# A change to a kernel

A Trainium2 kernel in raw Bass. Each change is traced through the code before it is run; then its result is given, and at the end why.

## The inputs

From the reference program:

~~~python
D_MODEL = 1024
BATCH = 1
SEQ = 512
DEPTH = 2
N_A_LAYERS = DEPTH // 2
N_B_LAYERS = DEPTH - N_A_LAYERS
A_HEADS = 16
A_HEAD_DIM = D_MODEL // A_HEADS
A_QKV_WIDTH = 3 * A_HEADS * A_HEAD_DIM
Q_BLOCK = 128
B_GROUPS = ((128, 1), (512, 4), (2048, 16))
B_N_GROUPS = len(B_GROUPS)
B_HEADS_PER_GROUP = 8
B_HEAD_DIM = 64
B_WINDOW_STEPS = 128
B_Q_WIDTH = B_N_GROUPS * B_HEADS_PER_GROUP * B_HEAD_DIM
B_OUT_WIDTH = B_HEADS_PER_GROUP * B_HEAD_DIM
B_KV_WIDTH = 2 * B_Q_WIDTH
ALIBI_TOTAL_HEADS = B_N_GROUPS * B_HEADS_PER_GROUP
D_FF = 2816
CONV_WIDTH = 3
RMS_EPS = 1e-6
CHUNK = 64
N_EVEN = (DEPTH + 1) // 2
N_ODD = DEPTH // 2
EPS = 1e-6
ROPE_THETA = 10000.0
GM_GROUPS = 4
GM_GROUP_DIM = 128
GM_WIDTH = GM_GROUPS * GM_GROUP_DIM
GM_BLOCK = 128
MLA_HEADS = 8
MLA_Q_RANK = 384
MLA_KV_RANK = 256
MLA_NOPE = 64
MLA_ROPE = 32
MLA_V = 64
MLA_QK = MLA_NOPE + MLA_ROPE
ATTN_BLOCK = 128
EVEN_IN = 2 * GM_WIDTH + MLA_Q_RANK + MLA_KV_RANK + MLA_ROPE
RET_HEADS = 4
def setup_inputs(seed=0):
    out = dict(first_inputs(seed))
    for name, value in second_inputs(seed + 1).items():
        if name != "x":
            out[name + "_2"] = value
    return out
def setup_inputs(seed=0):
    import zlib
    import numpy as np
    out = dict(_drawn_inputs(seed))
    spreads = {}
    factors = {'mla_q_a_norm_2': 4.993,
     'mla_kv_a_norm_2': 3.434,
     'mla_q_norm_2': 4.904,
     'mla_k_norm_2': 5.011,
     'gm_v_norm_2': 3.221,
     'gm_b_s_2': 2.843,
     'ret_out_norm_2': 3.09}
    for name, (base, spread) in spreads.items():
        noise = np.random.default_rng([zlib.crc32(name.encode()), seed]).standard_normal(out[name].shape)
        drawn = base * np.exp(spread * noise) if base else spread * noise
        out[name] = __import__('jax').numpy.asarray(drawn.astype(out[name].dtype))
    for name, factor in factors.items():
        out[name] = (out[name] * factor).astype(out[name].dtype)
    return out
~~~

## The kernel

This version passes the check below. Parts that the changes do not touch are left out, as marked.

~~~python
from contextlib import ExitStack
import numpy as np
import concourse.bass as bass
from concourse import mybir
F32 = mybir.dt.float32
F32R = mybir.dt.float32r
BF16 = mybir.dt.bfloat16
U16 = mybir.dt.uint16
ALU = mybir.AluOpType
ACT = mybir.ActivationFunctionType
AX = mybir.AxisListType.X
S = 512
D = 1024
EPS = 1e-6
NEG = -1.0e38
# ... lines 16 to 18 left out
NSQ = 2
# ... lines 20 to 32 left out
    def __init__(self, key, matrix, K, groups, k0=0):
        self.key, self.matrix, self.K, self.k0 = key, matrix, K, k0
        self.groups = [list(g) for g in groups]
        self.first = 0
# ... lines 37 to 39 left out
        self.first = first
# ... lines 41 to 85 left out
class Signal:
    def __init__(self, sem, step=1):
        self.sem, self.step, self.n, self.value, self.known = sem, step, 0, {}, False
    def __call__(self, *events):
# ... lines 90 to 93 left out
        return self.sem, self.step
    def __getitem__(self, event):
        if not self.known:
            return self.sem, 0
        return self.sem, self.value[event]
    def again(self):
        self.n, self.known = 0, True
class Queue:
    def __init__(self, e):
        self.e, self.met = e, {}
    def wait_ge(self, sem, value):
        if value > self.met.get(id(sem), 0):
            self.met[id(sem)] = value
            self.e.wait_ge(sem, value)
# ... lines 108 to 112 left out
class Tiles:
    def __init__(self, nc):
        self.nc = nc
    def sb(self, scope, name, shape, dt=F32):
        return scope.enter_context(self.nc.sbuf_tensor("m_" + name, shape, dt))
    def ring(self, scope, name, n, shape, dt=F32):
        return [self.sb(scope, f"{name}{i}", shape, dt) for i in range(n)]
class Job:
    def __init__(self, n, par, h, segs):
        self.n, self.par, self.h, self.segs = n, par, h, segs
        self.width = sum(s["n"] for s in segs)
class Unit:
    def __init__(self, n, p, part, parts, jobs, g=0):
        self.n, self.p, self.part, self.jobs, self.g = n, p, part, jobs, g
        self.first, self.final = part == 0, part == parts - 1
def causal_units(pairs):
    units, nj = [], 0
    for p in range(pairs):
        for part, qbs in enumerate([(0, 1), (2,), (3,)]):
            jobs = []
            for par in range(2):
                segs, c0 = [], 0
# ... lines 135 to 142 left out
def dilated_units():
    units, nj = [], 0
    for p in range(4):
        for g in range(3):
            lots = [[(0, 1), (2, 3)], [(0, 1, 2, 3)], [(0, 1, 2, 3)]][g]
            for part, blks in enumerate(lots):
                jobs = []
                for par in range(2):
                    segs, c0 = [], 0
# ... lines 152 to 171 left out
def build(nc, a):
    ST, NCH = stages()
    ctx = ExitStack()
    with ctx:
        tl = Tiles(nc)
        sb, ring = tl.sb, tl.ring
        def sem(name, step=1):
            s = Signal(ctx.enter_context(nc.semaphore(name)), step)
            signals.append(s)
            return s
        signals = []
        ps = [ctx.enter_context(nc.psum_tensor(f"ps{i}", [128, 512], F32)) for i in range(8)]
# ... lines 184 to 187 left out
        cf = sb(ctx, "cf", [128, NCOL])
        ident = sb(ctx, "ident", [128, 128])
        identb = sb(ctx, "identb", [128, 128], BF16)
        maskb = sb(ctx, "maskb", [128, 2, 128], BF16)
        ones = sb(ctx, "ones", [128, 128])
        rbs = ring(ctx, "rb", 2, [128, S])
        diag = sb(ctx, "diag", [128, S])
        sqs = ring(ctx, "sq", NSQ, [128, S])
# ... lines 196 to 202 stand in the diff
            A_v = sb(c, "A_v", [128, 4, 1024])
            A_c3 = sb(c, "A_c3", [128, S], BF16)
            A_sel = sb(c, "A_sel", [128, 16, 128], BF16)
# ... lines 206 to 212 stand in the diff
        F_act, F_u, F_t, F_v = [], [], [], []
        for i in range(4):
            with ExitStack() as c:
                F_act.append(sb(c, f"F{i}act", [128, 11, 2, S], F32R))
                F_u.append(ring(c, f"F{i}u", 4, [128, S + 2]))
                F_t.append(ring(c, f"F{i}t", 4, [128, S]))
                F_v.append(ring(c, f"F{i}v", 2, [128, S]))
                if i == 1:
                    F_sum = sb(c, "F_sum", [128, S])
        with ExitStack() as c:
            B_q = sb(c, "B_q", [128, 12, S])
            B_v = sb(c, "B_v", [128, 4, 1536])
            B_stat = sb(c, "B_stat", [128, 4, 2, 2, 8])
            B_nat = sb(c, "B_nat", [128, 4, 3, 2, 8])
            B_top = sb(c, "B_top", [128, 4, 3, 8])
            B_rcr = sb(c, "B_rcr", [128, 16])
# ... lines 229 to 235 stand in the diff
        B_rows = qsum
        B_a3, B_pc = diag[:, :].bitcast(BF16)[:, 0:512], diag[:, :].bitcast(BF16)[:, 512:896].rearrange("p (n c) -> p n c", n=4)
        B_selp = [sqs[i][:, 0:384].bitcast(BF16).rearrange("p (n s) -> p n s", n=6) for i in range(2)]
        B_share, B_rest = (sqs[i][:, 384:480].rearrange("p (n g h) -> p n g h", n=4, g=3) for i in range(2))
        with ExitStack() as c:
# ... lines 241 to 245 left out
            with ExitStack() as c2:
# ... lines 247 to 255 left out
                E_sqk = ring(c2, "E_sqk", 2, [128, S])
                E_rb = ring(c2, "E_rb", 2, [128, S])
                E_rc = ring(c2, "E_rc", 2, [128, 8])
                E_gst = sb(c2, "E_gst", [128, 4, 12])
            with ExitStack() as c2:
                E_P = ring(c2, "E_P", 6, [128, S])
                E_PT = ring(c2, "E_PT", 3, [128, S])
                E_st = ring(c2, "E_st", 6, [128, 16])
# ... lines 264 to 270 stand in the diff
                    O_cs = sb(c2, "O_cs", [128, 2, S])
                    O_t = ring(c2, "O_t", 4, [128, S])
                O_D = sb(c1, "O_D", [128, 4, S])
                O_at = ring(c1, "O_at", 8, [128, S])
                O_h = ring(c1, "O_h", 2, [128, S])
            O_go = sb(c, "O_go", [128, 8, 2, S], F32R)
            O_u = ring(c, "O_u", 4, [128, S])
        first_squares = A_P + A_PT[0:1]
        A_units, B_units, E_units = causal_units(8), dilated_units(), causal_units(4)
# ... lines 280 to 284 left out
        def rb(nm):
            return rbs[NORMS[nm] % 2]
# ... lines 287 to 291 left out
        def bank(*key):
            return ps[bank_of.get(key, 0)]
        d_cf, d_id, d_idb, d_mk = (sem(f"d_{n}", 16) for n in ("cf", "id", "idb", "mk"))
        d_x = [sem(f"d_x{i}", 16) for i in range(4)]
        d_w = [sem(f"d_w{i}", 16) for i in range(NRAW)]
        d_sel, d_selE = (sem(f"d_{n}", 16) for n in ("sel", "selE"))
        d_selp = [sem(f"d_selp{i}", 16) for i in range(2)]
        d_bias = [sem(f"d_bias{g}", 16) for g in range(2)]
        d_gmw, d_gmb, d_oneh, d_rope = (sem(f"d_{n}", 16) for n in ("gmw", "gmb", "oneh", "rope"))
        d_ropeo, d_decay, d_out = (sem(f"d_{n}", 16) for n in ("ropeo", "decay", "out"))
        s_mm, s_stat, s_row, s_score, s_turn, s_pv = (sem(f"s_{n}") for n in ("mm", "stat", "row", "score", "turn", "pv"))
        s_sums, s_gate, s_tok, s_stats, s_back, s_alpha, s_spread, s_scale = (
            sem(f"s_{n}") for n in ("sums", "gate", "tok", "stats", "back", "alpha", "spread", "scale"))
        s_hi, s_xhi, s_sq, s_root, s_rowc = (sem(f"s_{n}") for n in ("hi", "xhi", "sq", "root", "rowc"))
        s_conv, s_silu, s_ahi, s_aev, s_soft, s_exp, s_pt, s_ohi = (
            sem(f"s_{n}") for n in ("conv", "silu", "ahi", "aev", "soft", "exp", "pt", "ohi"))
        s_lo, s_xlo, s_x, s_col, s_diag = (sem(f"s_{n}") for n in ("lo", "xlo", "x", "col", "diag"))
# ... lines 309 to 315 stand in the diff
            taken = {}
            def take(kind, *key):
                ids = dict(main=(0, 1, 2, 3, 4, 5), side=(6, 7), turn=(4, 5), score=(0, 1, 2, 3), out=(6, 7),
                           osc=(0, 1), opv=(2, 3, 4, 5))[kind]
                n = taken[kind] = taken.get(kind, -1) + 1
# ... lines 321 to 329 left out
            def project(s, half, ready, evacuated, hooks={}):
                at = s.first
                for g in s.groups:
                    own = {m: take("main", s.key, m) for m in g}
                    for k in range(s.K):
                        for m in g:
                            w, o = weights(at // CT), at % CT * 128
                            q.wait_ge(*ready(k))
                            if k == 0:
                                q.wait_ge(*free[own[m]])
# ... lines 340 to 352 left out
            def project_rows(s, half, ready, evacuated, fourths=lambda ci: False):
                at = s.first
                for ci, g in enumerate(s.groups):
                    own = [take("main", s.key, ci, tb) for tb in range(4)]
                    for k in range(s.K):
                        w, o = weights(at // CT), at % CT * 128
                        q.wait_ge(*ready(k))
                        for tb in range(4):
                            t = slice(tb, S, 4) if fourths(ci) else slice(128 * tb, 128 * tb + 128)
                            if k == 0:
                                q.wait_ge(*free[own[tb]])
# ... lines 364 to 374 left out
            def stat(nm, tile, summed):
                def hook():
                    b = take("side", "stat", nm)
                    q.wait_ge(*free[b])
# ... lines 379 to 388 left out
            def row(nm):
                def hook():
                    b = take("side", "row", nm)
                    q.wait_ge(*free[b])
                    q.wait_ge(*s_diag[nm])
                    e.matmul(ps[b][:, :], ones[:, :], diag[:, :], start=True, stop=True).then_inc(*s_row(nm))
# ... lines 395 to 401 left out
                return {13: [xstat(nm)], 19: [row(nm)]}
            def attention(pre, units, spec):
                P, PT = spec["P"], spec["PT"]
                def scores(u):
# ... lines 406 to 423 stand in the diff
                        q.wait_ge(*s_prob[pre, j.n])
                        q.wait_ge(*free[b])
                        for o in range(0, j.width, 128):
                            i = e.transpose(ps[b][:, o:o + 128], P[j.n % 6][:, o:o + 128], ident[:, :])
                        i.then_inc(*s_turn((pre, j.n)))
                        free[b] = s_pt[pre, j.n]
                def weighted(u):
                    if u.first:
# ... lines 432 to 434 left out
                    if u.first:
                        q.wait_ge(*free[b])
                    q.wait_ge(*spec["vready"])
                    lists = [[(j, s["c0"] + 128 * i, kb, s, i == 0, i == len(s["kbs"]) - 1) for s in j.segs
                              for i, kb in enumerate(s["kbs"])] for j in u.jobs]
                    for n in range(max(len(l) for l in lists)):
                        for l in lists:
                            if n < len(l):
                                j, c0, kb, s, first, final = l[n]
# ... lines 444 to 460 left out
                pass
            q.wait_ge(*s_ones["ones"])
            project(ST["ain"], xhalf, lambda k: s_xlo["mix0", k],
                    lambda m: s_step["forget", 0] if m == 24 else s_ev["ain", m],
# ... lines 465 to 476 stand in the diff
                evacuated=lambda u: s_olo["A", u.p]))
            project(ST["aout"], xhalf, lambda k: s_olo["A", k], lambda m: s_x["aout", m])
            def ffn(key, nm, hooks):
                act = F_act[int(key[1])]
                plain = key in ("f2", "f3")
                for h in range(2):
                    up, dn = ST[f"{key}.up{h}"], ST[f"{key}.dn{h}"]
                    project(up, xhalf, lambda k: s_xlo[nm, k], lambda m: s_ev[up.key, m], hooks if h == 0 else {})
# ... lines 485 to 489 left out
            q.wait_ge(*free[b])
            q.wait_ge(*s_rowc["mix1"])
            for n in range(4):
                i = e.matmul(ps[b][:, n:n + 1], rb("mix1")[0:1, n:S:4], ones[0:1, 0:1], start=True, stop=True)
            i.then_inc(*s_tok("tok"))
            free[b] = s_aev["tok"]
            project_rows(ST["bv"], xhalf, lambda k: s_xlo["kvn", k], lambda ci, tb: s_aev["bv", ci, tb],
# ... lines 497 to 504 stand in the diff
                q.wait_ge(*s_exp["B", B_units[4 * p + 3].jobs[-1].n])
                q.wait_ge(*s_zero["B"])
                for r in range(4):
                    i = e.transpose(ps[b][0:32, 128 * r:128 * r + 128], B_stat[:, r, :, :, :].rearrange("p g w h -> p (g w h)"),
                                    ident[:, :])
                i.then_inc(*s_stats(p))
                free[b] = s_soft["rows", p]
            def B_back(p, kind):
                b = take(kind, "back", p)
                q.wait_ge(*free[b])
# ... lines 515 to 519 left out
            def B_alpha(p, kind):
                b = take(kind, "alpha", p)
                q.wait_ge(*free[b])
                q.wait_ge(*s_step["pieces", "B", p])
# ... lines 524 to 527 left out
            def B_spread(p, g, kind):
                b = take(kind, "spread", p, g)
                q.wait_ge(*free[b])
# ... lines 531 to 535 left out
            def B_among(i):
                for p in range(4):
# ... lines 538 to 542 left out
                    if n == 5:
                        B_alpha(p, "turn")
                    if n in (6, 7) and p < 3:
                        B_spread(p, 0 if n == 6 else 2, "turn")
                        if n == 6:
# ... lines 548 to 557 stand in the diff
            def B_last(g):
                return lambda: B_spread(3, g, "side")
            project(ST["bout"], xhalf, lambda k: s_xlo["bmix", k], lambda m: s_x["bout", m],
                    {4: [lambda: B_alpha(3, "side")], 6: [B_last(0), B_last(1)], 8: [B_last(2)]})
            ffn("f1", "ffn1", after_outproj("ffn1"))
# ... lines 563 to 568 left out
            def sums(tile, h, squared):
                def hook():
# ... lines 571 to 573 left out
                    if n == 0:
                        q.wait_ge(*free[b])
# ... lines 576 to 590 left out
            for g in range(4):
                b = take("main", "gate", g)
                q.wait_ge(*free[b])
                q.wait_ge(*s_zero["wt"])
# ... lines 595 to 602 left out
            def E_scale(h):
                for name in ("q", "k"):
                    b = take("turn", "scale", name, h)
                    q.wait_ge(*free[b])
                    q.wait_ge(*s_step["r3"])
                    q.wait_ge(*d_selE["sel"])
# ... lines 609 to 617 left out
            attention("E", E_units, dict(
                P=E_P, PT=E_PT, before=E_before, among=nothing, vready=s_aev["ev", 0, 3],
                ready=lambda u, j: [s_step["scale", "q", j.h], s_step["scale", "k", j.h]],
                q=lambda u, j, s: E_q[0:96, j.h, 128 * s["qb"]:128 * s["qb"] + 128],
                k=lambda u, j, s: E_k[0:96, j.h, 0:s["n"]],
                more=lambda j, s: [(s["n"] - 128, 128, identb[:, :], maskb[:, 1, :])],
# ... lines 624 to 629 left out
            def O_scores(h):
                for kb in range(4):
                    n = S - 128 * kb
                    b = take("osc", "osc", h, kb)
                    q.wait_ge(*free[b])
                    for kk in range(2):
                        q.wait_ge(*s_step["rot", 2 * h + kk])
                        q.wait_ge(*s_step["rot", 8 + 2 * h + kk])
                        i = e.matmul(ps[b][:, 0:n], O_qk[:, 8 + 2 * h + kk, 128 * kb:128 * kb + 128],
                                     O_qk[:, 2 * h + kk, 128 * kb:S], start=kk == 0, stop=kk == 1)
                    i.then_inc(*s_score(("O", h, kb)))
                    free[b] = s_prob["O", h, kb]
            def O_weighted(h):
                own = [take("opv", "opv", h, n) for n in range(4)]
                q.wait_ge(*s_aev["ov", 3, 3])
                for kb in range(4):
                    q.wait_ge(*s_prob["O", h, kb])
                    for n in range(4):
                        if kb == 0:
                            q.wait_ge(*free[own[n]])
# ... lines 650 to 672 left out
        def vector_program(e):
# ... lines 674 to 692 left out
            def add_square(nm, k):
# ... lines 694 to 699 left out
                e.tensor_tensor(gather[:, :], gather[:, :], sqs[SQ[nm, k] % NSQ][:, :], ALU.add).then_inc(*s_acc((nm, k)))
# ... lines 701 to 716 left out
            def residual(s, m, before):
                q.wait_ge(*s_mm[s.key, m])
                q.wait_ge(*before(m))
                e.tensor_tensor(x[:, m, :], x[:, m, :], bank(s.key, m)[:, :], ALU.add).then_inc(*s_x((s.key, m)))
# ... lines 721 to 755 left out
            def attention(pre, units, spec):
# ... lines 757 to 762 left out
                def tops(u):
                    for j in u.jobs:
                        mx = columns(j)[1]
                        q.wait_ge(*s_score[pre, j.n])
# ... lines 767 to 769 left out
                        for si, s in enumerate(j.segs):
                            sc = bank(pre, "score", j.n)[:, s["c0"]:s["c0"] + s["n"]]
                            if pre == "B":
                                q.wait_ge(*spec["biased"](u))
# ... lines 774 to 778 left out
                        i.then_inc(*s_top((pre, j.n)))
                def negated(u):
                    for j in u.jobs:
                        ns = len(j.segs)
                        q.wait_ge(*s_top[pre, j.n])
                        e.tensor_scalar(stt[j.n % 6][:, 4:4 + ns], columns(j)[1], -1.0, None,
                                        ALU.mult).then_inc(*s_neg((pre, j.n)))
                def normalized(u):
                    for j in u.jobs:
                        ns = len(j.segs)
                        q.wait_ge(*s_exp[pre, j.n])
                        e.reciprocal(stt[j.n % 6][:, 12:12 + ns], columns(j)[0]).then_inc(*s_inv((pre, j.n)))
                    for j in u.jobs:
# ... lines 792 to 797 left out
                        else:
                            for si, s in enumerate(j.segs):
                                c = slice(s["c0"], s["c0"] + s["n"])
                                i = e.tensor_scalar(p[:, c], p[:, c], st[:, 12 + si:13 + si], None, ALU.mult)
                        i.then_inc(*s_prob((pre, j.n)))
                n = len(units)
                for i in range(n + 3):
                    if i < n:
# ... lines 806 to 814 stand in the diff
                pass
            def out_split(pre):
                def out(u):
                    p = u.p if pre == "A" else 4 + u.p
                    q.wait_ge(*s_ohi[pre, u.p])
                    e.tensor_tensor(xs[:, p, 1, :], bank(pre, "out", u.n)[:, :], xs[:, p, 0, :].bitcast(F32),
# ... lines 821 to 833 left out
            for k in range(1, 8):
                q.wait_ge(*s_psq["mix0", k])
# ... lines 836 to 839 left out
            def forget(g):
                z, s1, s2, s3 = A_cw
                q.wait_ge(*s_mm["ain", 24])
                q.wait_ge(*s_rowc["mix0"])
                e.tensor_tensor(z[:, :], bank("ain", 24)[0:16, :], rb("mix0")[0:16, :], ALU.mult).then_inc(*s_step(("forget", 0)))
                q.wait_ge(*s_step["forget", 0])
                e.tensor_scalar(z[:, :], z[:, :], col("bf", 0, 0, 16), None, ALU.add).then_inc(*s_step(("forget", 1)))
            def forget_sum():
                z, s1, s2, s3 = A_cw
                def done(i, n):
                    i.then_inc(*s_step(("forget", n)))
                    q.wait_ge(*s_step["forget", n])
                q.wait_ge(*s_soft["forget"])
                done(e.tensor_scalar(z[:, :], z[:, :], 0.0, None, ALU.min), 2)
                done(e.tensor_tensor(z[:, :], s1[:, :], z[:, :], ALU.subtract), 3)
                q.wait_ge(*s_zero["A"])
# ... lines 856 to 862 left out
            def ain(g):
                for m in g:
# ... lines 865 to 867 left out
                    q.wait_ge(*s_mm["ain", m])
                    q.wait_ge(*s_rowc["mix0"])
                    if m < 8:
                        i = e.scalar_tensor_tensor(out=A_q[:, m, :], in0=bank("ain", m)[:, :], scalar=0.125,
                                                   in1=rb("mix0")[:, :], op0=ALU.mult, op1=ALU.mult)
                    else:
                        i = e.tensor_tensor(A_k[:, m - 8, :], bank("ain", m)[:, :], rb("mix0")[:, :], ALU.mult)
                    i.then_inc(*s_ev(("ain", m)))
# ... lines 876 to 881 left out
            def ffn_conv(n, key, nm, before_key, nxt, gain):
                act, us, ts, vs = F_act[n], F_u[n], F_t[n], F_v[n]
                def convolved(s, pair, j, late):
                    for i, m in enumerate(pair):
# ... lines 886 to 888 left out
                        q.wait_ge(*s_zero["F", n])
                        e.tensor_tensor(u[:, 2:S + 2], bank(s.key, m)[:, :], rb(nm)[:, :], ALU.mult).then_inc(*s_ev((s.key, m)))
# ... lines 891 to 920 left out
            def ffn_gated(n, key, nm, before_key, nxt, gain):
                act, ts, vs = F_act[n], F_t[n], F_v[n]
                for h in range(2):
                    up, dn = ST[f"{key}.up{h}"], ST[f"{key}.dn{h}"]
                    def finish(j, up=up):
                        ta, tg, v = ts[(2 * j + 1) % 4], ts[(2 * j) % 4], vs[j % 2]
                        q.wait_ge(*s_silu[up.key, j])
                        q.wait_ge(*s_ev[up.key, up.groups[j][1]])
# ... lines 929 to 934 left out
                    def evacuate(g, up=up, finish=finish):
                        j = g[0] % 11
                        for i, m in enumerate(g):
# ... lines 938 to 941 left out
                            e.tensor_tensor(ts[(2 * j + i) % 4][:, :], bank(up.key, m)[:, :], rb(nm)[:, :],
                                            ALU.mult).then_inc(*s_ev((up.key, m)))
                    over(up, evacuate)
                    finish(10)
                    if h == 0:
                        over(dn, lambda g: [residual(dn, m, lambda m: s_x[before_key, m]) for m in g])
# ... lines 948 to 966 stand in the diff
            def B_keep(j):
                u = B_units[j.n // 2]
                a0, a1 = j.segs[0]["qb"], j.segs[-1]["qb"] + 1
                if u.g == 0:
                    return tuple(B_nat[:, a0:a1, 0, w, j.h] for w in range(2))
                return tuple(B_stat[:, a0:a1, u.g - 1, w, j.h] for w in range(2))
# ... lines 973 to 983 left out
            def B_shares(p):
# ... lines 985 to 993 left out
                q.wait_ge(*s_zero["B2"])
# ... lines 995 to 998 left out
                e.tensor_copy(piece(2), rest).then_inc(*s_step(("pieces", "B", p)))
            def B_mix(p, g):
                o = B_q[:, 4 * g + p, :]
                q.wait_ge(*s_spread[p, g])
                q.wait_ge(*s_ohi["B", 4 * g + p])
                e.tensor_tensor(o, o, bank("spread", p, g)[:, :], ALU.mult).then_inc(*s_step(("spread", p, g)))
                if g:
# ... lines 1006 to 1008 left out
                    e.tensor_tensor(B_q[:, p, :], B_q[:, p, :], o, ALU.add).then_inc(*s_step(("mix", p, g)))
# ... lines 1010 to 1023 left out
                    if n == 7:
                        B_mix(p, 2)
                    if n == 8:
                        B_split(p)
            def B_bias_of(u, j, s):
                if u.g == 0:
                    return B_bias[:, j.par, 256 - s["n"]:256]
                return B_bias[:, j.par, 128 + 128 * u.g:256 + 128 * u.g]
            attention("B", B_units, dict(P=B_P, st=B_st, before=nothing, among=B_among, keep=B_keep, bias=B_bias_of,
                                         biased=lambda u: d_bias[min(u.g, 1)]["bias", u.p], out=nothing))
            B_split(2)
            B_shares(3)
            for g in range(3):
                B_mix(3, g)
            B_split(3)
            out_projection(ST["bout"], "ffn1", "ffn1", lambda m: s_x["f0.dn1", m])
# ... lines 1040 to 1043 left out
            def two_norms():
# ... lines 1045 to 1048 left out
                e.tensor_tensor(r2[:, 4:8], r2[:, 0:4], bank("stat", "m2_0")[:, 0:4], ALU.mult).then_inc(*s_col(("both", 1)))
# ... lines 1050 to 1067 left out
            def scaled(m, t):
                q.wait_ge(*s_mm["ei", m])
                q.wait_ge(*s_rowc["m2_0"])
                return e.tensor_tensor(t[:, :], bank("ei", m)[:, :], R[:, :], ALU.mult)
            def ei(g):
                for m in g:
                    if m < 5:
# ... lines 1075 to 1078 left out
                        scaled(m, t).then_inc(*s_ev(("ei", m)))
# ... lines 1080 to 1090 left out
                    elif m == 5:
                        t = E_t[1]
                        q.wait_ge(*s_mm["ei", 5])
                        q.wait_ge(*s_rowc["m2_0"])
                        e.tensor_tensor(E_kpe[64:128, :], bank("ei", 5)[64:128, :], R[64:128, :], ALU.mult).then_inc(*s_ev(("ei", 5)))
                        q.wait_ge(*s_ev["ei", 5])
# ... lines 1097 to 1099 left out
                        e.tensor_tensor(t[64:96, :], E_kpe[96:128, :], E_gcs[1][96:128, :], ALU.mult).then_inc(*s_step(("kpe", 0)))
                        q.wait_ge(*s_sq["kpe", 1])
                        q.wait_ge(*s_step["kpe", 0])
                        e.tensor_tensor(E_kpe[64:96, :], E_kpe[64:96, :], E_gcs[1][64:96, :], ALU.mult).then_inc(*s_step(("kpe", 1)))
                        q.wait_ge(*s_step["kpe", 1])
                        e.tensor_tensor(E_kpe[64:96, :], E_kpe[64:96, :], t[64:96, :], ALU.add).then_inc(*s_step(("kpe", 2)))
                    else:
# ... lines 1107 to 1110 left out
                        elif m == 7:
                            q.wait_ge(*s_step["kpe", 2])
                        else:
                            q.wait_ge(*s_soft["u", m - 8])
                        scaled(m, t).then_inc(*s_ev(("ei", m)))
# ... lines 1116 to 1131 left out
            def ek(g):
# ... lines 1133 to 1135 left out
                e.tensor_tensor(E_k[0:64, m, :], bank("ek", m)[0:64, :], E_rb[1][0:64, :], ALU.mult).then_inc(*s_ev(("ek", m)))
                if m % 2:
                    group_norm(m // 2)
            def eq(g):
# ... lines 1140 to 1143 left out
                e.tensor_tensor(E_q[:, m, :], bank("eq", m)[:, :], E_rb[0][:, :], ALU.mult).then_inc(*s_ev(("eq", m)))
# ... lines 1145 to 1218 left out
                        e.tensor_tensor(x1, x1, O_t[i1][:, :], ALU.subtract).then_inc(*s_step(("rot", m - 1)))
                        q.wait_ge(*s_step["cos", m])
                        e.tensor_tensor(x2, x2, O_t[i2][:, :], ALU.add).then_inc(*s_step(("rot", m)))
# ... lines 1222 to 1268 left out
        def scalar_program(e):
# ... lines 1270 to 1311 left out
            def root(nm, dim, rcol):
                q.wait_ge(*s_stat[nm])
                q.wait_ge(*d_cf["cf"])
                e.activation(rcol[:, 4:8], bank("stat", nm)[:, 0:4], ACT.Sqrt, scale=1.0 / dim,
                             bias=col("eps")).then_inc(*s_root(nm))
# ... lines 1317 to 1322 left out
            def xnorms():
                root("fm", D, rc("fm"))
                q.wait_ge(*s_col["both", 1])
                e.activation(rc("m2_0")[:, 4:8], rc("m2_0")[:, 4:8], ACT.Sqrt, scale=1.0 / D,
                             bias=col("eps")).then_inc(*s_root("m2_0"))
# ... lines 1328 to 1395 left out
            def ain(g):
# ... lines 1397 to 1465 left out
            def bq(g):
# ... lines 1467 to 1469 left out
            def B_keep(j):
                u = B_units[j.n // 2]
                a0, a1 = j.segs[0]["qb"], j.segs[-1]["qb"] + 1
# ... lines 1473 to 1536 left out
            def ei(g):
                for m in g:
# ... lines 1539 to 1550 left out
                    elif m == 5:
                        q.wait_ge(*s_ev["ei", 5])
                        for i in range(2):
                            e.activation(E_sqk[i][64:96, :], E_kpe[64:96, :], ACT.Square).then_inc(*s_sq(("kpe", i)))
                        root("kva", 256, E_rc[1])
                    else:
                        q.wait_ge(*s_ev["ei", m])
# ... lines 1558 to 1566 left out
            def ek(g):
                m = g[0]
                q.wait_ge(*s_ev["ek", m])
                q.wait_ge(*s_sq["kpe", m % 2])
# ... lines 1571 to 1573 left out
                if m % 2:
# ... lines 1575 to 1580 left out
                    e.activation(E_gst[:, tb, 4:8], E_gst[:, tb, 0:4], ACT.Sqrt, scale=1.0 / 128,
                                 bias=col("eps")).then_inc(*s_soft(("groot", tb)))
            def eq(g):
                m = g[0]
                out = turn_of("eq", m)
                q.wait_ge(*s_ev["eq", m])
# ... lines 1587 to 1593 left out
            e.activation(E_t[0][0:16, :], bank("sums")[0:16, :], ACT.Sqrt, scale=1.0 / 96,
                         bias=col("eps", 0, 0, 16)).then_inc(*s_soft("norms"))
# ... lines 1596 to 1607 left out
            for h in range(1, 5):
                for n in range(4):
                    q.wait_ge(*s_pv["O", h - 1, 3])
                    o = O_qk[:, [2 * h - 2, 2 * h - 1, 6 + 2 * h, 7 + 2 * h][n], :]
                    e.activation(o, bank("opv", h - 1, n)[:, :], ACT.Copy).then_inc(*s_ohi(("O", h - 1, n)))
# ... lines 1613 to 1616 left out
            def og(n):
                s = ST[f"og{n}"]
                def evacuate(g):
# ... lines 1620 to 1628 left out
                    q.wait_ge(*s_ev[s.key, m])
# ... lines 1630 to 1640 left out
        def gpsimd_program(e):
            q = Queue(e)
            def load(out, src, d, event):
                e.dma_start(out, src).then_inc(*d(event))
            load(ident[:, :], a["ident"], d_id, "id")
            load(identb[:, :].bitcast(U16), a["identb"], d_idb, "idb")
            load(maskb[:, :, :].bitcast(U16), a["maskb"], d_mk, "mk")
            for k in range(8):
                q.wait_ge(*d_x[k // 2]["x"])
                out = first_squares[k - 1] if k else qsum
                e.tensor_tensor(out[:, :], x[:, k, :], x[:, k, :], ALU.mult).then_inc(*s_psq(("mix0", k)))
# ... lines 1652 to 1670 stand in the diff
                    i = e.memset(u[:, 0:2], 0.0)
                i.then_inc(*s_zero(("F", n)))
# ... lines 1673 to 1699 stand in the diff
            load(E_wt[:, :, :], a["gmw"], d_gmw, "gmw")
            load(E_bB[:, :, :], a["gmb"], d_gmb, "gmb")
            load(E_oneh[:, :, :], a["oneh"], d_oneh, "oneh")
            load(E_rope[:, :], a["ropem"], d_rope, "rope")
            e.memset(E_r3[:, :], 0.0).then_inc(*s_zero("E"))
            q.wait_ge(*s_zero["E"])
            q.wait_ge(*d_gmw["gmw"])
            e.memset(E_wt[64:128, :, 0:64], 0.0).then_inc(*s_zero("wt"))
            q.wait_ge(*s_zero["wt"])
            for m in range(8):
                q.wait_ge(*s_step["kpe", 2])
                e.tensor_copy(E_k[64:96, m, :], E_kpe[64:96, :]).then_inc(*s_kpe(m))
            q.wait_ge(*s_mm["f2.dn1", 7])
            load(O_cs[:, :, :], a["ropeo"], d_ropeo, "ropeo")
            for m in range(1, 16, 2):
                x1, x2 = O_qk[:, m - 1, :], O_qk[:, m, :]
                q.wait_ge(*s_ev["oi", m])
                q.wait_ge(*d_ropeo["ropeo"])
                if m >= 4:
                    q.wait_ge(*s_step["rot", m - 4])
                e.tensor_tensor(O_t[(m - 1) % 4][:, :], x2, O_cs[:, 1, :], ALU.mult).then_inc(*s_rot(("sin", m - 1)))
                e.tensor_tensor(O_t[m % 4][:, :], x1, O_cs[:, 1, :], ALU.mult).then_inc(*s_rot(("sin", m)))
            q.wait_ge(*s_step["rot", 15])
            load(O_D[:, :, :], a["decay"], d_decay, "decay")
            for h in range(4):
                for n in range(4):
# ... lines 1726 to 1728 left out
                    if n == 0:
                        if h >= 2:
                            q.wait_ge(*s_stat["ret", h - 2])
                        e.tensor_tensor(t[:, :], o, o, ALU.mult).then_inc(*s_hsum((h, 0)))
                        continue
                    q.wait_ge(*s_hsum[h, n - 1])
                    e.tensor_tensor(sqs[0][:, :], o, o, ALU.mult).then_inc(*s_hsum((h, n, "square")))
                    q.wait_ge(*s_hsum[h, n, "square"])
                    e.tensor_tensor(t[:, :], t[:, :], sqs[0][:, :], ALU.add).then_inc(*s_hsum((h, n)))
        def sync_program(e):
            q = Queue(e)
            e.dma_start(cf[:, :], a["cf"]).then_inc(*d_cf("cf"))
            def load(c):
                if c >= NRAW:
                    q.wait_ge(*s_hi[c - NRAW])
                    q.wait_ge(*s_lo[c - NRAW])
                e.dma_start(raw[c % NRAW][:, :], a["w"][c]).then_inc(*d_w[c % NRAW](("w", c)))
# ... lines 1746 to 1766 left out
def host_consts():
# ... lines 1768 to 1778 left out
    sel = np.zeros((128, 16, 128), f)
# ... lines 1780 to 1791 left out
    bias = np.full((128, 8, 512), NEG, f)
# ... lines 1793 to 1805 left out
        return (np.arange(S, dtype=f)[:, None] * inv[None, :]).astype(np.float64).T
# ... lines 1807 to 1907 left out
~~~

## The check

Each version is built for the chip and then run in the instruction-level simulator with its race detector on. The run must end, and the outputs must be finite and agree with the reference within bounds. A version can fail by a data race, a semaphore race, a deadlock, NaN or inf, wrong values, a read of memory that it has not written, or a refusal by the build. The simulator fills memory that was never written with NaN and refuses most reads of bytes that still belong to an earlier tile.

## Change 1, to the kernel above

~~~diff
--- before.py
+++ after.py
@@ -196,7 +196,7 @@
         qsum = sb(ctx, "qsum", [128, S])
         rcs = ring(ctx, "rcol", 2, [128, 8])
         gfm = sb(ctx, "gfm", [128, 8])
-        line = sb(ctx, "line", [128, 8])
+        line = sb(ctx, "line", [128, 24])
         with ExitStack() as c:
             A_q = sb(c, "A_q", [128, 8, S])
             A_k = sb(c, "A_k", [128, 8, S])
@@ -206,7 +206,6 @@
             A_cw = ring(c, "A_cw", 4, [16, S])
             A_onr = sb(c, "A_onr", [16, S])
             A_cmid = sb(c, "A_cmid", [16, S], BF16)
-            A_qz = [ring(c, f"A_qz{p}", 2, [128, S]) for p in range(2)]
             A_P = ring(c, "A_P", 6, [128, S])
             A_PT = ring(c, "A_PT", 3, [128, S])
             A_st = ring(c, "A_st", 6, [128, 16])
@@ -229,7 +228,6 @@
             with ExitStack() as c2:
                 B_k = sb(c2, "B_k", [128, 12, S])
                 B_bias = sb(c2, "B_bias", [128, 2, 512])
-                B_qz = [ring(c2, f"B_qz{p}", 1, [128, S]) for p in range(2)]
                 B_P = ring(c2, "B_P", 6, [128, S])
                 B_PT = ring(c2, "B_PT", 3, [128, S])
                 B_st = ring(c2, "B_st", 6, [128, 16])
@@ -264,7 +262,7 @@
         with ExitStack() as c:
             O_qk = sb(c, "O_qk", [128, 16, S])
             O_rb = ring(c, "O_rb", 4, [128, S])
-            O_rc = sb(c, "O_rc", [128, 4, 8])
+            O_rc = sqs[1][:, 0:32].rearrange("p (h c) -> p h c", h=4)
             with ExitStack() as c1:
                 O_v = sb(c1, "O_v", [128, 4, 2048])
                 with ExitStack() as c2:
@@ -309,7 +307,7 @@
         s_ev, s_step, s_tap, s_gated, s_alo, s_olo, s_ones, s_acc = (
             sem(f"s_{n}") for n in ("ev", "step", "tap", "gated", "alo", "olo", "ones", "acc"))
         s_top, s_neg, s_inv, s_prob = (sem(f"s_{n}") for n in ("top", "neg", "inv", "prob"))
-        s_psq, s_zero, s_pad, s_rot, s_hsum, s_kpe = (sem(f"s_{n}") for n in ("psq", "zero", "pad", "rot", "hsum", "kpe"))
+        s_psq, s_zero, s_rot, s_hsum, s_kpe = (sem(f"s_{n}") for n in ("psq", "zero", "rot", "hsum", "kpe"))
         def tensor_program(e):
             q = Queue(e)
             free = [(s_ones.sem, 0)] * 8
@@ -406,18 +404,23 @@
                     for j in u.jobs:
                         b = take("score", pre, "score", j.n)
                         q.wait_ge(*free[b])
+                        free[b] = s_top[pre, j.n] if pre == "B" else s_exp[pre, j.n]
                         for w in spec["ready"](u, j):
                             q.wait_ge(*w)
-                        for si, s in enumerate(j.segs):
-                            out = ps[b]
+                    for si in range(len(u.jobs[0].segs)):
+                        last = {}
+                        for j in u.jobs:
+                            s = j.segs[si]
+                            last[j] = e.matmul(bank(pre, "score", j.n)[:, s["c0"]:s["c0"] + s["n"]], spec["q"](u, j, s),
+                                               spec["k"](u, j, s), start=True, stop=not spec["more"](j, s))
+                        for j in u.jobs:
+                            s = j.segs[si]
                             more = spec["more"](j, s)
-                            i = e.matmul(out[:, s["c0"]:s["c0"] + s["n"]], spec["q"](u, j, s), spec["k"](u, j, s),
-                                         start=True, stop=not more)
                             for ei, (o, n, lt, rh) in enumerate(more):
-                                i = e.matmul(out[:, s["c0"] + o:s["c0"] + o + n], lt, rh, start=False,
-                                             stop=ei == len(more) - 1)
-                        i.then_inc(*s_score((pre, j.n)))
-                        free[b] = s_top[pre, j.n] if pre == "B" else s_exp[pre, j.n]
+                                last[j] = e.matmul(bank(pre, "score", j.n)[:, s["c0"] + o:s["c0"] + o + n], lt, rh,
+                                                   start=False, stop=ei == len(more) - 1)
+                            if s is j.segs[-1]:
+                                last[j].then_inc(*s_score((pre, j.n)))
                 def turn(u):
                     for j in u.jobs:
                         b = take("turn", pre, "turn", j.n)
@@ -465,12 +468,12 @@
                     {24: [xstat("mix0")], 32: [row("mix0")]})
             project_rows(ST["av"], xhalf, lambda k: s_xlo["mix0", k], lambda ci, tb: s_aev["av", ci, tb])
             def A_ready(u, j):
-                return [s_pad["A", u.p, j.par], s_ev["ain", 8 + u.p], s_step["forget", "c"], d_sel["sel"], d_idb["idb"],
+                return [s_ev["ain", u.p], s_ev["ain", 8 + u.p], s_step["forget", "c"], d_sel["sel"], d_idb["idb"],
                         d_mk["mk"], d_id["id"]]
             attention("A", A_units, dict(
                 P=A_P, PT=A_PT, before=nothing, among=nothing, ready=A_ready, vready=s_aev["av", 1, 3],
-                q=lambda u, j, s: A_qz[j.par][u.p % 2][:, 128 * s["qb"]:128 * s["qb"] + 128],
-                k=lambda u, j, s: A_k[:, u.p, 0:s["n"]],
+                q=lambda u, j, s: A_q[64 * j.par:64 * j.par + 64, u.p, 128 * s["qb"]:128 * s["qb"] + 128],
+                k=lambda u, j, s: A_k[64 * j.par:64 * j.par + 64, u.p, 0:s["n"]],
                 more=lambda j, s: [(s["n"] - 128, 128, identb[:, :], maskb[:, 0, :]),
                                    (0, s["n"], A_sel[:, j.h, :], A_c3[:, 0:s["n"]])],
                 v=lambda u, j, kb: A_v[:, kb, 64 * j.h:64 * j.h + 64],
@@ -497,8 +500,6 @@
                          lambda ci: ci > 0)
             def B_tile(u):
                 return 4 * u.g + u.p
-            def B_tokens(u, s):
-                return slice(128 * s["qb"], 128 * s["qb"] + 128) if u.g == 0 else slice(s["qb"], S, 4)
             def B_stats(p, kind):
                 b = take(kind, "stats", p)
                 q.wait_ge(*free[b])
@@ -548,10 +549,9 @@
                             B_spread(p, 1, "turn")
             attention("B", B_units, dict(
                 P=B_P, PT=B_PT, before=nothing, among=B_among, vready=s_aev["bv", 2, 3],
-                ready=lambda u, j: [s_pad["B", u.p, u.g, j.par], s_ev["bk", B_tile(u)]],
-                q=lambda u, j, s: B_qz[j.par][0][:, B_tokens(u, s)],
-                k=lambda u, j, s: B_k[:, B_tile(u), 128 * s["kbs"][0]:128 * s["kbs"][-1] + 128] if u.g == 0
-                else B_k[:, B_tile(u), s["qb"]:S:4],
+                ready=lambda u, j: [s_ev["bq", B_tile(u)], s_ev["bk", B_tile(u)]],
+                q=lambda u, j, s: B_q[64 * j.par:64 * j.par + 64, B_tile(u), 128 * s["qb"]:128 * s["qb"] + 128],
+                k=lambda u, j, s: B_k[64 * j.par:64 * j.par + 64, B_tile(u), 128 * s["kbs"][0]:128 * s["kbs"][-1] + 128],
                 more=lambda j, s: [],
                 v=lambda u, j, kb: B_v[:, kb, 512 * u.g + 64 * j.h:512 * u.g + 64 * j.h + 64],
                 evacuated=lambda u: s_ohi["B", B_tile(u)]))
@@ -806,9 +806,9 @@
                         spec["before"](units[i])
                         tops(units[i])
                         negated(units[i])
-                    spec["among"](i)
                     if 1 <= i <= n:
                         normalized(units[i - 1])
+                    spec["among"](i)
                     if i >= 3 and units[i - 3].final:
                         spec["out"](units[i - 3])
             def nothing(u):
@@ -948,19 +948,24 @@
                     else:
                         over(dn, residual_norm(dn, nxt, gain, lambda m: s_x[f"{key}.dn0", m]))
             ffn_conv(0, "f0", "ffn0", "aout", "mix1", "mix1")
+            def by_fourth(m, t):
+                return t[:, :] if m < 4 else t[:, :].rearrange("p (i r) -> p r i", r=4)
+            def as_stored(m, t):
+                return t[:, m, :] if m < 4 else t[:, m, :].rearrange("p (r i) -> p r i", r=4)
             def bq(g):
                 for m in g:
                     q.wait_ge(*s_mm["bq", m])
                     q.wait_ge(*s_rowc["mix1"])
-                    e.scalar_tensor_tensor(out=B_q[:, m, :], in0=bank("bq", m)[:, :], scalar=0.125, in1=rb("mix1")[:, :],
-                                           op0=ALU.mult, op1=ALU.mult).then_inc(*s_ev(("bq", m)))
+                    e.scalar_tensor_tensor(out=as_stored(m, B_q), in0=by_fourth(m, bank("bq", m)), scalar=0.125,
+                                           in1=by_fourth(m, rb("mix1")), op0=ALU.mult, op1=ALU.mult).then_inc(*s_ev(("bq", m)))
                 if g[-1] == 11:
                     for k in range(8):
                         xlo("kvn", k, "kvn")
             def bk(g):
                 for m in g:
                     q.wait_ge(*s_mm["bk", m])
-                    e.tensor_tensor(B_k[:, m, :], bank("bk", m)[:, :], rb("mix1")[:, :], ALU.mult).then_inc(*s_ev(("bk", m)))
+                    e.tensor_tensor(as_stored(m, B_k), by_fourth(m, bank("bk", m)), by_fourth(m, rb("mix1")),
+                                    ALU.mult).then_inc(*s_ev(("bk", m)))
             over(ST["bq"], bq)
             over(ST["bk"], bk)
             over(ST["bv"], lambda g: None)
@@ -1652,19 +1657,6 @@
             load(A_sel[:, :, :].bitcast(U16), a["sel"], d_sel, "sel")
             e.memset(A_c3[:, :], 0.0)
             e.memset(A_onr[:, :], 1.0).then_inc(*s_zero("A"))
-            def pad(pre, key, par, dest, src, ready):
-                q.wait_ge(*ready)
-                own = slice(64 * par, 64 * par + 64)
-                e.tensor_copy(dest[own, :], src[own, :]).then_inc(*s_pad((pre, *key, par)))
-            q.wait_ge(*s_zero["A"])
-            for par in range(2):
-                for i in range(2):
-                    e.memset(A_qz[par][i][64 * (1 - par):64 * (1 - par) + 64, :], 0.0).then_inc(*s_zero(("A", par, i)))
-            for p in range(8):
-                for par in range(2):
-                    if p >= 2:
-                        q.wait_ge(*s_score["A", A_units[3 * (p - 2) + 2].jobs[-1].n])
-                    pad("A", (p,), par, A_qz[par][p % 2], A_q[:, p, :], s_ev["ain", p])
             def margins(n, after):
                 q.wait_ge(*after)
                 for u in F_u[n]:
@@ -1673,27 +1665,18 @@
             margins(0, s_mm["aout", 7])
             q.wait_ge(*s_mm["f0.dn1", 7])
             e.memset(B_stat[:, :, :, :, :], 0.0).then_inc(*s_zero("B"))
-            q.wait_ge(*s_zero["B"])
-            for par in range(2):
-                e.memset(B_qz[par][0][64 * (1 - par):64 * (1 - par) + 64, :], 0.0).then_inc(*s_zero(("B", par)))
             for u in B_units:
                 if u.n == 4:
                     q.wait_ge(*s_mm["bv", 2, 3])
                     for half in range(2):
                         load(B_selp[half][:, :, :].bitcast(U16), a["selp"][:, 6 * half:6 * half + 6, :], d_selp[half], "selp")
-                    q.wait_ge(*s_pad["B", 0, 2, 1])
                     e.memset(B_pc[:, :, :], 0.0).then_inc(*s_zero("B2"))
                     q.wait_ge(*s_zero["B2"])
-                if u.first:
-                    for par in range(2):
-                        if u.n:
-                            q.wait_ge(*s_score["B", B_units[u.n - 1].jobs[-1].n])
-                        pad("B", (u.p, u.g), par, B_qz[par][0], B_q[:, 4 * u.g + u.p, :], s_ev["bq", 4 * u.g + u.p])
-                    if u.g < 2:
-                        a0, a1 = (0, 256) if u.g == 0 else (256, 512)
-                        if u.p:
-                            q.wait_ge(*s_top["B", B_units[u.n - (3 if u.g == 0 else 2)].jobs[-1].n])
-                        load(B_bias[:, :, a0:a1], a["biasB"][:, 2 * u.p:2 * u.p + 2, a0:a1], d_bias[u.g], ("bias", u.p))
+                if u.first and u.g < 2:
+                    a0, a1 = (0, 256) if u.g == 0 else (256, 512)
+                    if u.p:
+                        q.wait_ge(*s_top["B", B_units[u.n - (3 if u.g == 0 else 2)].jobs[-1].n])
+                    load(B_bias[:, :, a0:a1], a["biasB"][:, 2 * u.p:2 * u.p + 2, a0:a1], d_bias[u.g], ("bias", u.p))
             margins(1, s_mm["bout", 7])
             q.wait_ge(*s_mm["f1.dn1", 7])
             load(E_sel[:, :, :].bitcast(U16), a["sel"], d_selE, "sel")
~~~

### Trace

1. The diff in order.
- `line` grows from 8 to 24 columns, 32 to 96 bytes per partition.
- `A_qz` (4 x 2048 B) and `B_qz` (2 x 2048 B) go.
- `O_rc` becomes a view of `sqs[1]` columns 0:32.
- `s_pad` goes.
- `scores` is re-nested: banks are taken for both jobs first, then per segment the q.k matmuls of both jobs and then the `more` matmuls.
- A and B take q and k from 64-partition halves, with `s_ev` waits.
- `B_tokens` goes; q and k read `128*qb` and `128*kbs`.
- Vector `among(i)` moves behind `normalized(i-1)`.
- `bq` and `bk` write tiles 4 to 11 reordered by fourths.
- GpSimd loses its pads, zero fills and the waits with them.

2. Space. Block A falls by 8192 B and block B by 4096 B against +64 B. Block O changes by +64 - 128 = -64 B. E and F gain 64 B each; the E total cannot be formed because lines 241 to 255 are left out. That growth is small.

3. Does the zero padding still matter? Formerly K=128 with the other head's 64 rows zero. Now `A_q[64*par:64*par+64, u.p, ...]` meets `A_k` on the same rows, K=64, so the product is the same 64-term sum. Start partitions 0 and 64 are permitted row positions, and both operands start alike. The math is unchanged.

4. Could two row tiles meet in one PSUM bank? The Trainium skill's PSUM page states that different row tiles must not write one bank at once. The score kind cycles banks 0,1,2,3. Unit 0 has jobs 0 and 1 on banks 0 and 1; unit 1 has banks 2 and 3; unit 2 returns to 0 and 1. The rows 0-63 matmul goes to the first bank and the rows 64-127 matmul to the second. Unit 2 waits for `free[b]`, namely `s_exp` or `s_top` of jobs 0 and 1. Each `more` matmul uses all 128 rows, so it shares rows with the q.k matmul before it in that bank, and matmuls complete in program order by the TensorE page. In B, `more` is empty, and consecutive segments of one job stay on one row tile. The bank question closes.

5. Are the accumulation flags still right? For a two-segment job bank 0 sees q.k segment 0 with `start=True`, its mask, its selector, then q.k segment 1 with `start=True`. The second start clears bits over the bank, but segment 0 is finished. Bank 1 sees the same sequence. For a one-segment job the list is simply shorter. The partial sum is never cut.

6. Score counts. `if s is j.segs[-1]` fires once per job, on the last trip of `si`, for job 0 and then job 1. `last[j]` is the selector matmul in A, the mask in E and q.k in B. So s_score advances by two per unit in the old order. Both jobs of a unit are built from the same `qbs`, or `blks`, so their segment counts match. Setting `free[b]` earlier only records the event; the two jobs take different banks, so neither waits on itself.

7. Who writes q before PE reads it? For A, unit p waits `s_ev["ain", u.p]` and `s_ev["ain", 8+u.p]`; the increments sit on the Vector instructions that write `A_q[:, m, :]` and `A_k[:, m-8, :]`. For B, `s_ev["bq", tile]` and `s_ev["bk", tile]` do likewise. First tile 0, middle tile 5 and last tile 11 all have their own event.

8. B layout by hand. For m=4, `by_fourth` reads source element 4i+r at [r, i], and `as_stored` writes it at column 128r+i. Both views are [128, 4, 128], and `rb` gets the same view. The score slice `128*qb` then yields tokens qb, qb+4, ..., exactly the old `slice(qb, S, 4)`. For k the result needs kbs=[qb] in groups 1 and 2: `project_rows` stores V block tb as tokens tb::4 for those groups and `v` picks block kb, consistent with a one-block list; four segments fill 512 columns at 128 each. The builder lines 152 to 171 are left out, but the unchanged V path requires this. Strided fp32 reads of PSUM in the free dimension are legal for VectorE, and only one input is PSUM.

9. Does anything overwrite B_q while scores read it? `B_mix` uses `B_q[:, 4*g+p, :]` after `s_ohi["B", 4*g+p]`, so the attention output lands in the q tile. Formerly a copy protected q. The output exists only after the weighted matmuls of the tile's final part, and those need probabilities that need its scores. All reads of that tile precede the write. The overwrite covers the whole tile, so the reordered q layout is not left behind. The evacuation lines are left out, but the output dependency holds through PE's result.

10. Removed GpSimd waits. `load(B_bias...)` for unit 0 now follows only `s_mm["f0.dn1", 7]`. The F0 buffers are consumed by then: that matmul depends on all of `act`, which depends on u, t and v. For p=1, group 0, u.n=4 waits top of unit 1, the last group 0 unit of p=0. Group 1, u.n=6 waits top of unit 4, and Vector order places tops of units 2 and 3, the readers of columns 256:512, before it. The last, p=3, waits units 9 and 12. Each load also follows consumption of its predecessor, which waited on `d_bias`, so no increment mixes.

11. `memset(B_pc)` loses `s_pad["B",0,2,1]`. B_pc lies in `diag`, whose earlier reader is the mix1 row matmul. The retained `s_mm["bv", 2, 3]` comes later on PE, so the reader is finished. The same wait covers the loads into `sqs`, since the mix1 squares were summed before that row. In A, the memset's `s_zero("A")` is still waited by `forget_sum`, and the F margins wait for `aout` 7.

12. Can the Vector swap deadlock? Now `normalized(i-1)` precedes `among(i)`. It waits for `s_exp` of unit i-1, which needs `s_neg` of i-1, issued one trip earlier, and P slots six jobs back, turned for unit i-4. At i=4, 8 and the tail the same holds. Probabilities come no later relative to PE's turns. The ScalarE order is left out; nothing printed makes exp of i-1 need `among(i)`.

13. `O_rc` in `sqs[1]`. GpSimd's retention squares use `sqs[0]` only. `B_selp` and `B_rest` are finished layers earlier. Squares of the norm before the retention layer precede the evacuation of its projections, hence `s_stat["ret", 0]`; squares for the last FFN need the output projection, downstream of every head's scale. The view has shape [128, 4, 8], as before. No overlap in time.

14. Weighing. No fault follows from the printed lines. The riskiest new access is PE reading `B_q` directly while its tile later receives the output; the chain scores, probabilities, weighted, `s_ohi` closes it. The residual doubts are 64 B in E and the unseen ScalarE order. The forecast is a pass.

Verdict before the run: it passes the check (chance of passing: 85 in 100).

### Result

The version failed with a data race.

~~~text
RaceCondition: Single-core race (core 0)
WRITE(m_B_stat) without proper synchronization with prior op WRITE(m_B_stat) which is Pool instruction #24, but this WRITE is only synchronized with Pool instructions through #23.
Prior Instruction I-21052 :  PL Memset wait:S[s_mm]>=189 out=[dt.float32@m_B_stat_set:[[128, 128], [1, 128]]] mode=Const constant=0  update:S[s_zero]++1
Current Instruction I-14763 : DVE TENSOR_TENSOR_REDUCE_ADD_MAX wait:S[d_bias1]>=16 out=[dt.float32@m_B_P4_set:[[512, 128], [1, 128]], dt.float32@m_B_stat_set+8:[[128, 128], [32, 1]]] in=[dt.float32@ps0_set:[[512, 128], [1, 128]], dt.float32@m_B_bias_set+256:[[1024, 128], [1, 128]], -300000000000000000000000000000000000000, 1] isa_opcode=174 verify=True op_name=TENSOR_TENSOR_REDUCE_ADD_MAX rd1_en=True subdim=0 shape=CustomDveShape.TTSS imm2=0.0 row=1 perf_max=0 stateful=False 
~~~

## Why change 1 failed

Another version passed the same check. Against the failing version:

~~~diff
--- before.py
+++ after.py
@@ -1034,6 +1034,7 @@
                 if u.g == 0:
                     return B_bias[:, j.par, 256 - s["n"]:256]
                 return B_bias[:, j.par, 128 + 128 * u.g:256 + 128 * u.g]
+            q.wait_ge(*s_zero["B"])
             attention("B", B_units, dict(P=B_P, st=B_st, before=nothing, among=B_among, keep=B_keep, bias=B_bias_of,
                                          biased=lambda u: d_bias[min(u.g, 1)]["bias", u.p], out=nothing))
             B_split(2)
~~~

The change removed the chain from the memset of `B_stat` to the Vector engine's writes into it. `B_keep` returns `B_stat[:, a0:a1, u.g - 1, w, j.h]` for groups 1 and 2. The message names ps0, m_B_P4, bias +256 and B_stat +8: job 4 (bank 0, slot 4 % 6), group 1 (128+128·1=256), w=1. That is unit 2, the first to touch `B_stat`.

Before that write Vector waits for a score and for `d_bias1`. PE's `ready` list now holds only `s_ev["bq", ...]` and `s_ev["bk", ...]`, which come from Vector. The bias load follows the memset on Pool's queue with no wait for `s_zero["B"]` between. By the message, such issue order proves nothing: the write is synchronized "through #23", the memset being #24. The Trainium skill's GPSIMD page agrees that a Pool instruction does not hold back the next. PE's own `q.wait_ge(*s_zero["B"])` in `B_stats` stands behind a wait for `s_exp` of unit 3, too late to order unit 2's scores.

The repair's `q.wait_ge(*s_zero["B"])` in front of Vector's `attention("B", ...)` makes every later top wait for the memset. It is a real cure. ScalarE's sums are likely covered too, as exp follows Vector's `s_neg`.

On a chip a late memset would erase a maximum. The bias load and score matmuls leave much time, and no page settles whether it can be that late: not run.

The trace in hindsight. No step visited `e.memset(B_stat[:, :, :, :, :], 0.0).then_inc(*s_zero("B"))`. Step 10, "Removed GpSimd waits", followed the bias loads and step 11 `B_pc`, but neither listed the deleted `q.wait_ge(*s_zero["B"])` nor asked what it had ordered. Step 7 replaced the `s_pad` wait by `s_ev` and checked only who writes q and k. It assumed that `s_pad` carried nothing else.

The printed code shows what it carried in the passing kernel. Pool waited for `s_zero["B"]`, then issued the `B_qz` memsets and the pads; PE waited for `s_pad`, and Vector for PE's score. Listing the remaining printed waits on `s_zero["B"]` gives one, on PE in `B_stats`, while the printed Vector `B_keep` returns slices of the same tensor for Vector to write, with no such wait printed on Vector.

Step 14's "No fault follows from the printed lines" is therefore false. The recounts of units 1, 4, 9 and 12, of banks 0 to 3 and of 8192, 4096 and 128 bytes hold.

To carry over. When a staging copy and its semaphore are removed, list every earlier write on that engine that the semaphore also ordered, here a memset, and find for each later writer as well as reader the wait that still covers it. A DMA issued after a Pool memset, with no wait for the memset and no explicit drain between, is no such cover.
